# A change to a kernel

A Trainium2 kernel in raw Bass. Each change is traced through the code before it is run; then its result is given, and at the end why.

## The inputs

From the reference program:

~~~python
D_MODEL = 1024
BATCH = 1
SEQ = 512
DEPTH = 1
CHUNK = 64
MIX_WIDTH = D_MODEL
POOL_WIDTH = D_MODEL // 2
POOL_GROUPS = 4
POOL_GROUP_DIM = POOL_WIDTH // POOL_GROUPS
POOL_WINDOWS = (2, 4, 8, 16)
GDN_WIDTH = MIX_WIDTH - POOL_WIDTH
GDN_HEADS = 4
GDN_HEAD_DIM = GDN_WIDTH // GDN_HEADS
CONV_WIDTH = 4
D_FF = 4 * D_MODEL
EPS = 1e-6
IN_WIDTH = POOL_WIDTH + 4 * GDN_WIDTH + 2 * GDN_HEADS
DEPTH_2 = 2
N_MIXERS = 2
NEG_INF = -1e30
FORCE_SCORE = 1e9
N_HEADS = 16
HEAD_DIM = 64
N_KV_GROUPS = 4
HEADS_PER_GROUP = N_HEADS // N_KV_GROUPS
ATTN_WIDTH = N_HEADS * HEAD_DIM
KV_WIDTH = N_KV_GROUPS * HEAD_DIM
CMP_BLOCK = 32
CMP_STRIDE = 16
CMP_HIDDEN = 256
SEL_BLOCK = 64
SEL_TOPK = 16
WINDOW = 512
Q_BLOCK = 64
NSA_IN = ATTN_WIDTH + 6 * KV_WIDTH + 3 * N_HEADS + ATTN_WIDTH
SSM_WIDTH = D_MODEL
SSM_GROUP = 16
SSM_GROUPS = SSM_WIDTH // SSM_GROUP
SSM_STATE = 64
SCAN_CHUNK = 128
DT_MIN = 1e-3
DT_MAX = 1e-1
_drawn_inputs = setup_inputs
def setup_inputs(seed=0):
    out = dict(first_inputs(seed))
    for name, value in second_inputs(seed + 1).items():
        if name != "x":
            out[name + "_2"] = value
    return out
def setup_inputs(seed=0):
    import zlib
    import numpy as np
    out = dict(_drawn_inputs(seed))
    spreads = {}
    factors = {'norm_mix': 3.092,
     'gdn_norm': 7.112,
     'norm_mlp': 3.416,
     'l0_norm_2': 7.109,
     'l0_cmp_k_pe_2': 8.0,
     'l0_cmp_v_pe_2': 34.094,
     'l1_norm_2': 27.38,
     'l1_log_dt_2': 83.176,
     'l1_lambda_re_2': 200.0,
     'l1_lambda_im_2': 70.744,
     'l1_b_re_2': 139.92,
     'l1_b_im_2': 133.24,
     'l1_c_re_2': 130.688,
     'l1_c_im_2': 111.784,
     'final_norm_2': 23.804}
    for name, (base, spread) in spreads.items():
        noise = np.random.default_rng([zlib.crc32(name.encode()), seed]).standard_normal(out[name].shape)
        drawn = base * np.exp(spread * noise) if base else spread * noise
        out[name] = __import__('jax').numpy.asarray(drawn.astype(out[name].dtype))
    for name, factor in factors.items():
        out[name] = (out[name] * factor).astype(out[name].dtype)
    return out
~~~

## The kernel

This version passes the check below. Parts that the changes do not touch are left out, as marked.

~~~python
import numpy as np
import concourse.bass as bass
from concourse import mybir
from contextlib import ExitStack
STOP = 99
D = 1024
T = 512
KT = D // 128
TT = T // 128
EPS = 1e-6
NEG = -1e30
NHG = 4
CH = 64
NCH = T // CH
FT = 4 * D // 128
PAD = 16
PW = T + PAD
# ... lines 18 to 22 left out
NCMP = (T - CMPB) // CMPS + 1
# ... lines 24 to 28 left out
NPAIR = SG // 2
SLOTS = dict(inp=20, out=8, up0=16, down0=16, up1=16, down1=16, nsa=16, val=4, zed=8, nout=8, sin=16, glu=16, sout=8)
TILES = dict(inp=20, out=8, up0=16, down0=8, up1=16, down1=8, nsa=16, val=4, zed=8, nout=8, sin=16, glu=16, sout=8)
def bases(counts):
    at, out = 0, {}
# ... lines 34 to 37 left out
SLOT0, NSLOT = bases(SLOTS)
# ... lines 39 to 51 left out
def build(nc, A, scratch, out_dram):
# ... lines 53 to 58 left out
    with ctx:
        def sb(name, shape):
            return ctx.enter_context(nc.sbuf_tensor(name, shape, f32))
        def sem(name):
            return ctx.enter_context(nc.semaphore(name))
        f32r = mybir.dt.float32r
        plan = [nc.sbuf_base + -nc.sbuf_base % 64]
        def place(name, shape, dtype=f32, over=None, at=0):
            size = 4 * int(np.prod(shape[1:]))
            if over is None:
                start = plan[0]
                plan[0] += size + -size % 64
            else:
                start = PLACE[over] + at
            PLACE[name] = start
            return nc.alloc_sbuf_tensor_at(name, shape, dtype, offset=start)
        PLACE = {}
        KB = 1024
        hT = place("hT", [128, KT, T])
        uT = place("uT", [128, KT, T])
        mixT = place("mixT", [128, KT, T])
        uH = place("uH", [128, KT, T], f32r, over="uT")
        uL = place("uL", [128, KT, T], f32r, over="mixT")
        RING_FF = 4
        RING = 4
        raw = place("raw", [128, RING, 512])
        wh = place("wh", [128, RING, 512], f32r)
        wl = place("wl", [128, RING, 512], f32r)
        bigA = place("bigA", [128, 16704])
        bigB = place("bigB", [128, 16384])
# ... lines 89 to 100 stand in the diff
            return consts[:, a:a + CONST_W[name]]
        def param(name):
            a = PARAM_AT[name]
            return params[:, a:a + PARAM_W[name]]
        def view(t, at, *dims):
            n = int(np.prod(dims))
            v = t[:, at:at + n]
            if len(dims) == 2:
                return v.rearrange("p (a b) -> p a b", b=dims[1])
            if len(dims) == 3:
                return v.rearrange("p (a b c) -> p a b c", b=dims[1], c=dims[2])
            return v
        uflat = uT[:, :, :].rearrange("p a b -> p (a b)")
        ident, ones = const("ident"), const("ones")
        projT = view(bigA, 0, 20, PW)
        qkvT = view(bigA, 20 * PW, 12, T)
        GA = TT * NHG * 128
        arr = [view(bigB, i * GA, TT, NHG * 128) for i in range(8)]
        brr = [view(bigA, 4 * PW + i * GA, TT, NHG * 128) for i in range(3)]
        urr = [view(uflat, i * GA, TT, NHG * 128) for i in range(2)]
        dec, kd, kbe, vb, Mm, aiT, Aa, Xx = arr
        A2, A2T, A4 = brr
        A4T, Rr = urr
        kcT, val, AT, A8, Yy, Bm32, Bm64, aS = kbe, vb, Xx, Aa, A2, A2T, A4, A2
        gB = Mm
        abS = small[:, 0:32].rearrange("p (t c) -> p t c", c=8)
        w_ab = small[:, 32:96]
        gx, ga, ge, gl, gg, bta, gc, eg, ekd, beg = (small[:, 96 + 16 * i:112 + 16 * i] for i in range(10))
        nalog = small[:, 256:272]
        egl = small[:, 272:304]
# ... lines 131 to 137 stand in the diff
        pooled = view(bigB, 4096, 4, T)
        eps_ap, one_ap, zero_ap = small[:, 304:305], small[:, 305:306], small[:, 307:308]
        nsT = view(bigA, 0, 16, T)
        zsT = view(bigA, 8192, KT, T)
        vtok = view(bigA, 12288, TT, 512)
        relu, squared = view(bigB, 8192, 4, T), view(bigB, 10240, 4, T)
        swapped = view(bigB, 8192, 4, T)
        blk = [view(bigB, 10240 + 1984 * i, NG, CMPB // 2, NCMP) for i in range(2)]
        kcmp = view(bigA, 16320, 2, NCMP)
        vcmp = bigA[0:NCMP, 16384:16384 + NG * DH]
        w1 = [bigB[:, 0:4096], bigB[:, 4096:8192]]
        w2 = [bigB[:, 14208:14336], bigB[:, 14336:14464]]
        w_gate = bigB[:, 14464:14848]
        hid = [view(bigB, 14848 + 248 * i, 2, NG, NCMP) for i in range(2)]
# ... lines 152 to 161 left out
        UNITS = [(t, half, qt) for t in range(KT) for half in range(2) for qt in range(TT)]
# ... lines 163 to 166 left out
        yF = view(bigB, 8192, KT, T)
        yD = view(bigB, 12288, KT, T)
        ptab = ([view(bigA, 12288 + 288 * i, 9, NPAIR) for i in range(2)]
                + [view(consts, CONST_AT["dist"] + 288 * i, 9, NPAIR) for i in range(2)])
        pk = [bigA[:, 13440 + 32 * i:13472 + 32 * i] for i in range(16)]
        BWT = [view(bigB, 4096 * i, NPAIR, 128) for i in range(2)]
        Tm = view(bigB, 4096, SG // 2, 128)
        Kl = bigB[0:SC, 0:4096].rearrange("p (g c) -> p g c", c=128)
        Eri = [view(bigB, 8192 + 2048 * i, NPAIR, NC8) for i in range(2)]
        tmpS = [bigB[:, 12288 + 1024 * i:13312 + 1024 * i] for i in range(2)]
        rho = view(bigB, 12288, NPAIR, NC8)
        rot = [bigB[:, 2048 * i:2048 * i + 2048] for i in range(2)]
        bc = [view(bigB, 14336 + 512 * i, NPAIR, SC) for i in range(4)]
        CA = [view(uflat, 0, NPAIR, 128), view(mixT[:, :, :].rearrange("p a b -> p (a b)"), 0, NPAIR, 128)]
        mag = view(bigA, 13952, 9, NPAIR)
# ... lines 182 to 193 stand in the diff
        cs_sub = sem("cmp_max_subtracted")
        cs_mm, cs_x, cs_exp, cs_p, cs_t, cs_ev = (sem(f"cmp_{n}") for n in
                                                  ("scores", "shifted", "exp", "probs", "transposed", "probsT"))
        ds_ready = sem("slopes_ready")
        at_qk, at_s, at_m, at_e, at_p, at_t, at_ev, at_v, at_o = (sem(f"att_{n}") for n in
# ... lines 199 to 208 left out
        t_zero, t_in = sem("lag_matrix_zero"), sem("lag_matrix_filled")
        y_mm, y_ev, y_stored, y_in, y_d, y_act, y_g = (sem(f"y_{n}") for n in (
            "product", "evicted", "stored", "regrouped", "skip", "gelu", "split"))
        glu_s, glu_m, glu_lead, glu_o = sem("glu_sigmoid"), sem("glu_gated"), sem("glu_lead"), sem("glu_out")
        y_lead = sem("y_lead")
# ... lines 214 to 220 stand in the diff
        half_used = sem("half_used")
        x_full, x_lead = sem("x_full"), sem("x_lead")
        tile_evicted = sem("tile_evicted")
        rms_sq, rms_sum, rms_std, rms_out = sem("rms_squares"), sem("rms_sum"), sem("rms_std"), sem("rms_out")
        dvc = sem("dve_chain")
        acc_ = sem("act_chain")
        pads0 = sem("pads_zero")
        ab_ready, ab_copied = sem("ab_ready"), sem("ab_copied")
        pooled_done, pool_mm, pool_out = sem("pooled"), sem("pool_product"), sem("pool_out")
        conv_step, conv_silu = sem("conv_step"), sem("conv_silu")
        l2_sq, l2_sum, l2_std, l2_out = sem("l2_squares"), sem("l2_sum"), sem("l2_std"), sem("l2_out")
        gate_a, gate_b = sem("gate_scalar_engine"), sem("gate_vector_engine")
        gate_mm = sem("gate_cumsum")
        row_mm, row_dec, row_exp, dec_exp = sem("row_sums"), sem("row_masked"), sem("row_exp"), sem("decay_ready")
        qd_done = sem("q_decayed")
# ... lines 236 to 244 stand in the diff
        ROUNDS = ["attn", "attnT", "ktok", "vtok", "gram", "AT", "A2", "A2T", "R2", "A4", "A4T", "R4",
                  "A8", "R8", "X32", "Y32", "R32", "X64", "Y64", "R64", "val", "kcT"]
        def hd(x, tt, h):
            return x[:, tt, h * 128:(h + 1) * 128]
        @block.sync
        def _(sp):
            for j in range(RING):
                sp.dma_start(raw[:, j, :], A["wstream"][j]).then_inc(half_loaded[j], 16)
            with sp.Fori(1, LIM // RING) as m:
                for j in range(RING):
                    sp.wait_ge(half_split, m * RING + j - RING + 1)
                    sp.dma_start(raw[:, j, :], A["wstream"][m * RING + j]).then_inc(half_loaded[j], 16)
            if STOP < 99:
                for q in (s_wab, s_wpool, s_param, s_const):
                    sp.wait_ge(q, 16)
        @block.tensor
        def _(pe):
            u_parts = (uH, uL)
# ... lines 263 to 267 left out
            def product(out, left, right, first, last):
                (lh, ll), (rh, rl) = left, right
                pe.matmul(out, lh, rh, start=first, stop=False)
                pe.matmul(out, lh, rl, start=False, stop=False)
                return pe.matmul(out, ll, rh, start=False, stop=last)
            def half_slot(out, n, j, right, first, last, ready=None):
                pe.wait_ge(half_split, n + 1)
                for k in range(4):
                    if ready is not None:
                        pe.wait_ge(ready[0], ready[1] + k + 1)
# ... lines 278 to 280 left out
            def tile_group(name, m, x, first=False, ready=None):
                for t in range(4):
                    if not first:
                        pe.wait_ge(tile_evicted, m * 4 + TILE0[name] + t - 3)
                    for h in range(2):
                        half_slot(ps[:, t, :], m * 8 + 2 * SLOT0[name] + 2 * t + h, (2 * t + h) % RING,
                                  lambda k: (x[0][:, h * 4 + k, :], x[1][:, h * 4 + k, :]), h == 0, h == 1,
                                  (ready[0], ready[1] + 4 * h) if ready is not None and t == 0 else None)
            def linear(name, x=(uH, uL), first=False, ready=None):
                tile_group(name, 0, x, first=first, ready=ready)
                with pe.Fori(1, TILES[name] // 4) as m:
                    tile_group(name, m, x)
            pe.wait_ge(s_const, 16)
            rms_pe(0)
# ... lines 295 to 306 stand in the diff
                pe.wait_ge(pooled_done, g + 1)
                pe.wait_ge(tile_evicted, TILES["inp"])
                pe.matmul(ps[:, g, :], w_pool[:, g, :], pooled[:, g, :], start=True, stop=True).then_inc(pool_mm, 1)
            for i in range(8):
                pe.wait_ge(l2_sq, i + 1)
                if i < 1:
# ... lines 313 to 319 stand in the diff
            pe.matmul(ps[:, 0, 16:32], const("block"), gg, start=True, stop=True)
            for c in range(2):
                i = pe.matmul(ps[:, 0, 32 + 16 * c:48 + 16 * c], const("half")[:, 128 * c:128 * c + 128], gg,
                              start=True, stop=True)
            i.then_inc(gate_mm, 1)
            for tt in range(TT):
# ... lines 326 to 328 left out
                for h in range(NHG):
# ... lines 330 to 332 left out
            if STOP <= 2:
# ... lines 334 to 364 left out
            for r, name in enumerate(ROUNDS):
                for tt in range(TT):
                    if r:
                        pe.wait_ge(rnd_ev, 4 * (r - 1) + tt + 1)
                    for h in range(NHG):
# ... lines 370 to 376 left out
            if STOP <= 3:
                return
            pe.wait_ge(rnd_ev, 4 * len(ROUNDS))
            pe.wait_ge(qd_done, TT)
            for c in range(NCH):
# ... lines 382 to 397 stand in the diff
                    o = ps[:, 5 + 2 * half, h * CH:(h + 1) * CH]
                    pe.matmul(o, S[:, h * 128:(h + 1) * 128], qkvT[:, h, c * CH:(c + 1) * CH], start=True, stop=False)
                    i = pe.matmul(o, vnew[P, h * 128:(h + 1) * 128],
                                  aiT[P, tt, h * 128 + 64 * half:h * 128 + 64 * half + 64], start=False, stop=True)
                i.then_inc(sc_o, 1)
            for h in range(NHG):
# ... lines 404 to 411 stand in the diff
                pe.wait_ge(ff_room, RING_FF + FT // 2 * (part + 1))
                with pe.Fori(0, 2) as m:
                    for t in range(4):
                        pe.wait_ge(tile_evicted, m * 4 + TILE0[f"down{part}"] + t - 3)
                        for h in range(4):
                            half_slot(ps[:, t, :], m * 16 + 2 * SLOT0[f"down{part}"] + 4 * t + h, h,
# ... lines 418 to 420 left out
            if STOP <= 4:
                return
            linear("nsa", ready=(rms_out, 3 * KT))
            pe.wait_ge(tile_evicted, TILE0["val"])
            for k in range(KT):
                pe.wait_ge(half_split, 2 * SLOT0["val"] + k + 1)
                for tt in range(TT):
                    tok = slice(tt * 128, (tt + 1) * 128)
# ... lines 429 to 440 stand in the diff
            pe.wait_ge(s_w1, 32)
            for x in range(2):
                pe.wait_ge(blk_done, x + 1)
                for ht in range(2):
                    for l in range(CMPB // 2):
# ... lines 446 to 451 left out
            for half in range(2):
                for ht in range(2):
                    i = pe.matmul(ps[64 * half:64 * half + 64, 7, 0:2 * NCMP], w2[0][:, ht * 64:(ht + 1) * 64],
# ... lines 455 to 464 left out
            for tt in range(TT):
                if tt >= 2:
                    pe.wait_ge(cs_x, tt - 1)
                for t in range(KT):
                    for half in range(2):
                        P = slice(64 * half, 64 * half + 64)
# ... lines 471 to 483 left out
            def scores(u):
                t, half, qt = UNITS[u]
                P = slice(64 * half, 64 * half + 64)
# ... lines 487 to 493 left out
            def turn(u):
                t, half, qt = UNITS[u]
# ... lines 496 to 502 left out
            def values(u):
                t, half, qt = UNITS[u]
# ... lines 505 to 550 left out
            def lag_kernel(m):
                if m >= 2:
                    pe.wait_ge(k_ev, m - 1)
                for q in range(4):
                    for half in range(2):
                        pair = m * 4 + q
                        P = slice(64 * half, 64 * half + 64)
# ... lines 558 to 565 left out
            def chunk_outputs(m):
                if m >= 2:
                    pe.wait_ge(y_ev, m - 1)
                for q in range(8):
                    for half in range(2):
                        pair = m * 8 + q
                        g = 2 * pair + half
                        P = slice(64 * half, 64 * half + 64)
# ... lines 574 to 601 left out
        def _(act):
# ... lines 603 to 610 left out
            act.dma_start(w_ab, A["w_ab"]).then_inc(s_wab, 16)
            act.dma_start(bigB[:, 0:512], A["w_pool"]).then_inc(s_wpool, 16)
            def rms_act(n):
                for k in range(KT):
                    act.activation(uT[:, k, :], hT[:, k, :], ACT.Square).then_inc(rms_sq, 1)
                act.wait_ge(rms_sum, n + 1)
                act.activation(rms[:, :], ps[:, 4, :], ACT.Sqrt, scale=1.0 / D, bias=eps_ap).then_inc(rms_std, 1)
            full = [0]
            def lead(dst):
                n = full[0]
                full[0] += 1
                act.wait_ge(x_full, n + 1)
                act.activation(dst, xs[:, n % 2, :], ACT.Copy).then_inc(x_lead, 1)
            act.wait_ge(s_x, 16)
            act.wait_ge(pads0, 3)
            rms_act(0)
            for k in range(KT):
                lead(uH[:, k, :])
            def evict(name, lo, hi, f):
                with act.Fori(lo // 4, hi // 4) as m:
# ... lines 631 to 651 stand in the diff
                    act.wait_ge(l2_out, i - 1)
                act.activation(l2n[:, i % 2, :], ps[:, 4 + i % 2, :], ACT.Sqrt, bias=eps_ap).then_inc(l2_std, 1)
            act.wait_ge(gate_b, 1)
            own(act.activation(ge, ga, ACT.Exp, scale=-1.0))
            act.activation(gl, ge, ACT.Ln, bias=one_ap).then_inc(gate_a, 1)
# ... lines 657 to 660 left out
            act.activation(egl, ps[:, 0, 32:64], ACT.Exp).then_inc(gate_a, 1)
            act.activation(ekd, gl, ACT.Exp).then_inc(gate_a, 1)
            for tt in range(TT):
                act.wait_ge(row_dec, tt + 1)
                for h in range(NHG):
                    i = act.activation(hd(dec, tt, h), hd(dec, tt, h), ACT.Exp, bias=gc[:, tt * 4 + h:tt * 4 + h + 1])
                i.then_inc(dec_exp, 1)
# ... lines 668 to 673 stand in the diff
                act.wait_ge(sc_o, c + 1)
                src = ps[:, 5 + 2 * (c % 2), 0:NHG * CH].rearrange("p (h c) -> p h c", c=CH)
                act.activation(gdnO[:, :, c * CH:(c + 1) * CH], src, ACT.Copy).then_inc(sc_oe, 1)
            act.wait_ge(sc_oe, NCH)
            sq = urr[1].rearrange("p a b -> p (a b)")
            for h in range(NHG):
                act.activation(sq[:, h * T:(h + 1) * T], gdnO[:, h, :], ACT.Square).then_inc(go_sq, 1)
# ... lines 681 to 688 stand in the diff
                act.dma_start(w1[x], A[f"cmp_{n}_w1"]).then_inc(s_w1, 16)
                act.dma_start(w2[x], A[f"cmp_{n}_w2"]).then_inc(s_w2, 16)
            act.dma_start(w_gate, A["w_gate"]).then_inc(s_wgate, 16)
            for k in range(KT):
                lead(uH[:, k, :])
            for part in range(2):
                name = f"up{part}"
                if part:
                    act.wait_ge(tile_evicted, TILE0[name])
                with act.Fori(0, FT // 8) as m:
                    for j in range(4):
                        act.wait_ge(half_used, m * 8 + 2 * SLOT0[name] + 2 * j + 2)
                        act.activation(relu[:, j, :], ps[:, j, :], ACT.Relu).then_inc(tile_evicted, 1)
                        act.wait_ge(tile_evicted, m * 4 + TILE0[name] + j + 1)
                        act.wait_ge(ff_room, m * 4 + part * FT // 2 + j + 1)
                        act.activation(squared[:, j, :], relu[:, j, :], ACT.Square).then_inc(ff_sq, 1)
                        act.wait_ge(ff_sq, m * 4 + part * FT // 2 + j + 1)
                        act.activation(ffH[:, m * 4 + j, :], squared[:, j, :], ACT.Copy).then_inc(ff_lead, 1)
# ... lines 707 to 716 left out
            act.wait_ge(half_used, 2 * SLOT0["val"] + KT)
            for tt in range(TT):
                act.activation(vtok[:, tt, :], ps[:, tt, :], ACT.Copy).then_inc(tile_evicted, 1)
            act.wait_ge(g_mm, 1)
            act.activation(small[:, 308:500], ps[:, 5, 0:192], ACT.Sigmoid).then_inc(g_out, 1)
            act.wait_ge(tile_evicted, TILE0["nsa"] + 16)
# ... lines 723 to 736 left out
            for n in range(16):
                act.wait_ge(cs_t, n + 1)
                tt, b = n // 4, n % 4
                act.activation(pcT[:, b * 4:b * 4 + 4, tt * 128:(tt + 1) * 128],
                               ps[0:NCMP, 4 + n % 2, :].rearrange("p (h q) -> p h q", q=128), ACT.Copy).then_inc(cs_ev, 1)
            for n in range(len(UNITS) + 2):
                if n < len(UNITS):
                    t, half, qt = UNITS[n]
                    W = (qt + 1) * 128
                    act.wait_ge(at_m, n + 1)
                    for b in range(2):
                        i = act.activation(prob[:, n % 3, b, 0:W], prob[:, n % 3, b, 0:W], ACT.Exp,
                                           bias=anmax[:, n % 3, b:b + 1], accum_out=asum[:, n % 3, b:b + 1])
                    i.then_inc(at_e, 1)
                if n >= 2:
# ... lines 752 to 756 left out
                    act.activation(probT[:, u % 3, :, 0:W], ps[:, 4:6, 0:W], ACT.Copy).then_inc(at_ev, 1)
# ... lines 758 to 770 left out
            act.activation(pk[7], pk[5], ACT.Sin, scale=0.5).then_inc(ssm_a, 1)
            act.wait_ge(tile_evicted, TILE0["nout"] + 8)
# ... lines 773 to 775 left out
            def store_b(c):
                for ri in range(2):
                    for q in range(2):
                        act.wait_ge(bt_mm, c * 4 + ri * 2 + q + 1)
                        act.activation(BWT[ri].rearrange("p g c -> p (g c)")[:, (c * 8 + q * 4) * 128:(c * 8 + q * 4 + 4) * 128],
                                       ps[:, 4 + q, :], ACT.Copy).then_inc(bt_ev, 1)
# ... lines 782 to 796 left out
            for n in range(8):
                q, ri = n // 2, n % 2
                act.wait_ge(w_mm, n + 1)
                act.activation(wri[ri].rearrange("p g c -> p (g c)")[:, q * 512:(q + 1) * 512], ps[:, 4 + n % 2, :], ACT.Copy).then_inc(w_ev, 1)
            act.wait_ge(rot_in, 1)
            def store_kernel(m):
                act.wait_ge(k_mm, m + 1)
                n = m % 4
                act.activation(Kl[:, n * 8:n * 8 + 8, :].rearrange("p (q h) c -> p h q c", h=2),
                               ps[0:SC, m % 2 * 2:m % 2 * 2 + 2, :].rearrange("p h (q c) -> p h q c", c=128),
                               ACT.Copy).then_inc(k_ev, 1)
            def fill_lags(part):
                act.wait_ge(k_ev, (part + 1) * 4)
                for j in range(FR):
                    act.dma_start(Tm[112 - 16 * j:128 - 16 * j, :, 16 * j:128], Kl[:, :, 0:128 - 16 * j]).then_inc(t_in, 16)
            def store_y(part):
                for m in range(2 * part, 2 * part + 2):
                    act.wait_ge(y_mm, m + 1)
                    act.activation(uc[:, m * 16:m * 16 + 16, :].rearrange("p (q h) c -> p h q c", h=2),
                                   ps[:, 4 + m % 2 * 2:6 + m % 2 * 2, :].rearrange("p h (q c) -> p h q c", c=NC8),
                                   ACT.Copy).then_inc(y_ev, 1)
                act.wait_ge(y_ev, 2 * part + 2)
                act.dma_start(scratch["y"][part], uc[:, part * 32:part * 32 + 32, :]).then_inc(y_stored, 16)
            def load_y(part):
                act.wait_ge(y_stored, 16 * part + 16)
# ... lines 822 to 826 left out
            def gelu(part):
                for k in range(4 * part, 4 * part + 4):
# ... lines 829 to 831 left out
                    act.activation(uH[:, k, :], yD[:, k, :], ACT.Copy).then_inc(y_lead, 1)
# ... lines 833 to 848 left out
            with act.Fori(0, 4) as m:
                for x in range(2):
                    act.wait_ge(half_used, m * 8 + 2 * SLOT0["glu"] + 4 * x + 4)
                    act.wait_ge(tile_evicted, m * 4 + TILE0["glu"] + 2 * x - 2)
                    act.activation(sg[:, x, :], ps[:, 2 * x + 1, :], ACT.Sigmoid).then_inc(glu_s, 1)
                for x in range(2):
                    act.wait_ge(glu_m, m * 2 + x + 1)
                    act.activation(mH[:, m * 2 + x, :], gprod[:, x, :], ACT.Copy).then_inc(glu_lead, 1)
# ... lines 857 to 862 left out
        def _(pool):
            def split_weights(lo, hi):
                hi = min(hi, LIM)
                if hi <= lo:
                    return
                with pool.Fori(lo // RING, hi // RING) as m:
                    for j in range(RING):
                        pool.wait_ge(half_loaded[j], m * 16 + 16)
                        if lo:
                            pool.wait_ge(half_used, m * RING + j - RING + 1)
                        pool.tensor_tensor(wh[:, j, :], raw[:, j, :], zero_ap.to_broadcast([128, 512]), ALU.add).then_inc(half_lead, 1)
                        pool.wait_ge(half_lead, m * RING + j + 1)
                        pool.tensor_tensor(wl[:, j, :], raw[:, j, :], wh[:, j, :].bitcast(f32), ALU.subtract).then_inc(half_split, 1)
            pool.memset(projT[:, :, 0:PAD], 0.0).then_inc(pads0, 1)
            pool.memset(eps_ap, EPS).then_inc(pads0, 1)
# ... lines 878 to 886 stand in the diff
            for n in range(NH):
                t, half = n // 2, n % 2
                if n >= 2:
                    pool.wait_ge(at_s, 4 * (n - 1))
                pool.tensor_scalar(dsl[:, n % 2, :], const("dist"), const("slope")[:, half * 8 + t:half * 8 + t + 1], 0.0,
                                   ALU.mult, ALU.add).then_inc(ds_ready, 1)
            split_weights(2 * SLOT0["nout"] + RING, 2 * SLOT0["glu"])
            pool.wait_ge(tables, 1)
            pool.wait_ge(half_used, 2 * SLOT0["glu"])
            for c in range(4):
                gs = slice(16 + c * 4, 20 + c * 4)
# ... lines 898 to 912 left out
        def _(dve):
# ... lines 914 to 919 left out
            def rest(dst, leading):
                n = split[0]
                split[0] += 1
                dve.wait_ge(x_lead, n + 1)
                return dve.tensor_tensor(dst, xs[:, n % 2, :], leading.bitcast(f32), ALU.subtract)
            def rms_dve(n, weight, dst):
                dve.wait_ge(rms_std, n + 1)
                own(dve.reciprocal(rms[:, :], rms[:, :]))
                for k in range(KT + 1):
                    if k < KT:
                        if dst is None:
# ... lines 931 to 934 left out
                            i.then_inc(x_full, 1)
# ... lines 936 to 939 left out
                    if k and dst is None:
                        rest(uL[:, k - 1, :], uH[:, k - 1, :]).then_inc(rms_out, 1)
            def residual(name):
                with dve.Fori(0, 2) as m:
                    for j in range(4):
                        per = 2 * SLOTS[name] // TILES[name]
                        dve.wait_ge(half_used, (m * 4 + j + 1) * per + 2 * SLOT0[name])
                        dve.tensor_tensor(hT[:, m * 4 + j, :], hT[:, m * 4 + j, :], ps[:, j, :], ALU.add).then_inc(tile_evicted, 1)
# ... lines 948 to 967 left out
            with dve.Fori(0, 12) as n:
# ... lines 969 to 971 left out
                dve.tensor_scalar(y, projT[:, n + 4, PAD - 3:PW - 3], cw[:, bass.ds(n * CONV, 1)], None, ALU.mult).then_inc(conv_step, 1)
                for i in range(1, CONV):
                    dve.wait_ge(conv_step, n * 4 + i)
                    dve.scalar_tensor_tensor(y, projT[:, n + 4, PAD - 3 + i:PW - 3 + i], cw[:, bass.ds(n * CONV + i, 1)], y,
                                             ALU.mult, ALU.add).then_inc(conv_step, 1)
            dve.wait_ge(ab_ready, 1)
# ... lines 978 to 997 left out
            dve.tensor_tensor(gl, ps[:, 0, 16:32], gc, ALU.subtract).then_inc(gate_b, 1)
# ... lines 999 to 1001 left out
            for tt in range(TT):
                dve.wait_ge(row_mm, tt + 1)
                dve.scalar_tensor_tensor(dec[:, tt, :].rearrange("p (h c) -> p h c", c=128),
                                         ps[:, 4 + tt, :].rearrange("p (h c) -> p h c", c=128), -1.0, mneg,
                                         ALU.mult, ALU.add).then_inc(row_dec, 1)
# ... lines 1007 to 1014 left out
            for r, name in enumerate(ROUNDS):
                for tt in range(TT):
# ... lines 1017 to 1051 left out
                    elif name == "A8":
                        dve.tensor_copy(A8[:, tt, :], p)
                        i = masked(Bm64, tt, "low64")
                    else:
                        dst = {"A2": A2, "A2T": A2T, "A4": A4, "X32": Xx, "X64": Xx, "Y32": Yy, "Y64": Yy,
                               "val": val, "kcT": kcT}[name]
                        i = dve.tensor_copy(dst[:, tt, :], p)
                    i.then_inc(rnd_ev, 1)
                if name == "attn":
                    dve.wait_ge(row_exp, TT)
                    for tt in range(TT):
                        q = qkvT[:, 0:4, tt * 128:(tt + 1) * 128]
# ... lines 1064 to 1100 stand in the diff
            for part in range(2):
                with dve.Fori(0, FT // 8) as m:
                    for j in range(4):
                        dve.wait_ge(ff_lead, m * 4 + part * FT // 2 + j + 1)
                        dve.tensor_tensor(ffL[:, m * 4 + j, :], squared[:, j, :], ffH[:, m * 4 + j, :].bitcast(f32),
                                          ALU.subtract).then_inc(ff_room, 1)
                residual(f"down{part}")
            rms_dve(2, "norm_final", hT)
            rms_dve(3, "l0_norm", None)
            if STOP <= 4:
                return
            dve.wait_ge(swapped_in, 8 * 16)
            for x, name in enumerate(("kpe", "vpe")):
                for g in range(NG):
                    for par in range(2):
                        P = slice(64 * par, 64 * par + 64)
# ... lines 1117 to 1131 left out
            for tt in range(TT):
                cols = slice(tt * NCMP, (tt + 1) * NCMP)
# ... lines 1134 to 1136 left out
                dve.tensor_tensor(two, two, ps[:, tt % 2 * 2:tt % 2 * 2 + 2, 0:8 * NCMP], ALU.add).then_inc(cs_x, 1)
                dve.wait_ge(cs_x, tt + 1)
                own(dve.tensor_reduce(cm, pc[tt], AX.X, ALU.max))
                dve.tensor_tensor(pc[tt], pc[tt], wide(cm), ALU.subtract).then_inc(cs_sub, 1)
            for tt in range(TT):
                cols = slice(tt * NCMP, (tt + 1) * NCMP)
# ... lines 1143 to 1149 left out
            def shift(u):
                t, half, qt = UNITS[u]
# ... lines 1152 to 1164 left out
            def weigh(u):
                t, half, qt = UNITS[u]
# ... lines 1167 to 1173 left out
            def finish(t):
# ... lines 1175 to 1177 left out
                dve.tensor_tensor(xs[:, t % 2, :], ps[:, 6 + t % 2, :], zsT[:, t, :], ALU.mult).then_inc(x_full, 1)
            def finish_rest(t):
                rest(uL[:, t, :], uH[:, t, :]).then_inc(at_o, 1)
# ... lines 1181 to 1289 left out
            dve.wait_ge(half_used, 2 * SLOT0["sin"] + 32)
            for c in range(2):
# ... lines 1292 to 1301 left out
                dve.tensor_tensor(o[1], tv[0], tv[1], ALU.subtract).then_inc(ca_done, 1)
# ... lines 1303 to 1314 left out
            dve.tensor_tensor(wf[1], wf[1], rot[0], ALU.subtract).then_inc(rot_in, 1)
# ... lines 1316 to 1323 left out
            dve.tensor_tensor(wf[1], wf[1], Ef[1], ALU.add).then_inc(x_done, 1)
            for part in range(2):
                dve.wait_ge(y_in, (part + 1) * 32 * 16)
                if part:
                    dve.wait_ge(k_mm, 8)
                for k in range(4 * part, 4 * part + 4):
# ... lines 1330 to 1332 left out
                    dve.scalar_tensor_tensor(o, u_, param("d_skip")[:, k:k + 1], y_, ALU.mult, ALU.add).then_inc(y_d, 1)
                for k in range(4 * part, 4 * part + 4):
                    dve.wait_ge(y_lead, k + 1)
                    dve.tensor_tensor(uL[:, k, :], yD[:, k, :], uH[:, k, :].bitcast(f32), ALU.subtract).then_inc(y_g, 1)
            with dve.Fori(0, 4) as m:
                for x in range(2):
                    dve.wait_ge(glu_s, m * 2 + x + 1)
                    dve.tensor_tensor(gprod[:, x, :], ps[:, 2 * x, :], sg[:, x, :], ALU.mult).then_inc(tile_evicted, 2)
                    dve.wait_ge(tile_evicted, m * 4 + TILE0["glu"] + 2 * x + 2)
                    dve.tensor_tensor(gprod[:, x, :], gprod[:, x, :], szT[:, m * 2 + x, :], ALU.mult).then_inc(glu_m, 1)
                for x in range(2):
                    dve.wait_ge(glu_lead, m * 2 + x + 1)
                    dve.tensor_tensor(mL[:, m * 2 + x, :], gprod[:, x, :], mH[:, m * 2 + x, :].bitcast(f32),
                                      ALU.subtract).then_inc(glu_o, 1)
# ... lines 1347 to 1349 left out
def constants():
# ... lines 1351 to 1366 left out
    tok = p[:, :, None] + 128 * np.arange(TT)[None, :, None]
# ... lines 1368 to 1381 left out
def lay_out(i):
    a = {}
    w_in = i["w_in"][0]
    nsa = i["l0_w_in_2"]
# ... lines 1386 to 1392 left out
    val = v_both.reshape(4, 2, 128, 512).transpose(0, 2, 1, 3).reshape(4, 128, 1024)
# ... lines 1394 to 1410 left out
    pair = lambda v: v.reshape(NPAIR, 128, -1).transpose(1, 0, 2).reshape(128, -1)
# ... lines 1412 to 1443 left out
~~~

## The check

Each version is built for the chip and then run in the instruction-level simulator with its race detector on. The run must end, and the outputs must be finite and agree with the reference within bounds. A version can fail by a data race, a semaphore race, a deadlock, NaN or inf, wrong values, a read of memory that it has not written, or a refusal by the build. The simulator fills memory that was never written with NaN and refuses most reads of bytes that still belong to an earlier tile.

## Change 1, to the kernel above

~~~diff
--- before.py
+++ after.py
@@ -89,12 +89,14 @@
         ffH = place("ffH", [128, FT // 2, T], f32r, over="bigA")
         ffL = place("ffL", [128, FT // 2, T], f32r, over="bigA", at=32 * KB)
         mH = place("mH", [128, KT, T], f32r, over="bigB")
-        mL = place("mL", [128, KT, T], f32r, over="bigB", at=16 * KB)
+        mL = place("mL", [128, KT, T], f32r, over="bigB", at=32 * KB)
         consts = place("const_table", [128, NCONST])
         params = place("param_table", [128, NPARAM])
         rms = place("rms", [128, T])
         xs = place("xs", [128, 2, T])
         small = place("small", [128, 704])
+        wabH, wabL = place("wabH", [128, 64], f32r), place("wabL", [128, 64], f32r)
+        wgH, wgL = (place(n, [128, 384], f32r, over="bigB", at=4 * (15360 + 384 * i)) for i, n in enumerate(("wgH", "wgL")))
         ps = ctx.enter_context(nc.psum_tensor("ps", [128, 8, 512], f32))
         def const(name):
             a = CONST_AT[name]
@@ -131,7 +133,7 @@
         Sst = view(mixT[:, :, :].rearrange("p a b -> p (a b)"), 4 * T, 2, 512)
         vnew = mixT[:, 6, :]
         l2n = mixT[:, 4:6, :]
-        sqb = urr
+        sq_qk = view(bigB, 12288, 8, T)
         gdnO = view(uflat, 0, NHG, T)
         w_pool = view(bigB, 0, 4, 128)
         ptmp = [bigB[:, 1024:1024 + PW], bigB[:, 2048:2048 + PW]]
@@ -182,12 +184,12 @@
         mag8 = small[:, 308:340]
         rK = [small[:, 340 + 32 * i:372 + 32 * i] for i in range(6)]
         baS = [bigA[:, 14240 + 1024 * i:15264 + 1024 * i] for i in range(2)]
-        sg = view(bigB, 8192, 2, T)
-        gprod = view(bigB, 9216, 2, T)
+        sg = view(bigB, 4096, 2, T)
+        gprod = view(bigB, 5120, 2, T)
         s_w1 = sem("cmp_w1_loaded")
         swapped_in = sem("halves_swapped")
         s_w2 = sem("cmp_w2_loaded")
-        s_wgate = sem("w_gate_loaded")
+        s_wgate, wgate_split = sem("w_gate_loaded"), sem("w_gate_split")
         g_mm, g_out = sem("gate_product"), sem("gates_ready")
         blk_done, cmp_h, cmp_act, cmp_mm, cmp_out = (sem(f"compress_{n}") for n in
                                                      ("windows", "hidden", "silu", "product", "ready"))
@@ -214,7 +216,7 @@
         s_x = sem("x_loaded")
         s_const = sem("consts_loaded")
         s_param = sem("params_loaded")
-        s_wab = sem("w_ab_loaded")
+        s_wab, wab_split = sem("w_ab_loaded"), sem("w_ab_split")
         s_wpool = sem("w_pool_loaded")
         half_loaded = [sem(f"half{j}_loaded") for j in range(RING)]
         half_lead, half_split = sem("half_lead"), sem("half_split")
@@ -236,9 +238,9 @@
         rnd_mm, rnd_ev = sem("round_product"), sem("round_evicted")
         sc_k, sc_v, sc_u, sc_s, sc_o, sc_oe = (sem(f"scan_{n}") for n in
                                               ("k_state", "v_new", "update", "state", "out", "out_copied"))
-        go_sq, go_sum, go_std, go_out = sem("gdn_squares"), sem("gdn_sum"), sem("gdn_std"), sem("gdn_out")
+        go_sq, go_sum, go_std = sem("gdn_squares"), sem("gdn_sum"), sem("gdn_std")
         ff_sq, ff_lead, ff_room = sem("ff_squared"), sem("ff_lead"), sem("ff_places_freed")
-        m_split = sem("mixed_split")
+        m_lead, m_split = sem("mixed_lead"), sem("mixed_split")
         out_done = sem("out_written")
         LIM = {1: 40, 2: 40, 3: 40, 4: 184, 5: 256}.get(STOP, 2 * NSLOT)
         block = ctx.enter_context(nc.Block())
@@ -295,12 +297,12 @@
             linear("inp", first=True, ready=(rms_out, 0))
             if STOP <= 1:
                 return
-            pe.wait_ge(s_wab, 16)
+            pe.wait_ge(wab_split, 2)
             for tt in range(TT):
                 for k in range(KT):
-                    for part in range(2):
-                        i = pe.matmul(ps[:, 5, tt * 8:(tt + 1) * 8], u_parts[part][:, k, tt * 128:(tt + 1) * 128].bitcast(f32),
-                                      w_ab[:, k * 8:(k + 1) * 8], start=k == 0 and part == 0, stop=k == KT - 1 and part == 1)
+                    tok = slice(tt * 128, (tt + 1) * 128)
+                    i = product(ps[:, 5, tt * 8:(tt + 1) * 8], (uH[:, k, tok], uL[:, k, tok]),
+                                (wabH[:, k * 8:(k + 1) * 8], wabL[:, k * 8:(k + 1) * 8]), k == 0, k == KT - 1)
             i.then_inc(ab_ready, 1)
             pe.wait_ge(s_wpool, 16)
             for g in range(4):
@@ -313,7 +315,7 @@
                     pe.wait_ge(ab_copied, 1)
                 if i >= 2:
                     pe.wait_ge(l2_std, i - 1)
-                pe.matmul(ps[:, 4 + i % 2, :], ones, uT[:, i, :], start=True, stop=True).then_inc(l2_sum, 1)
+                pe.matmul(ps[:, 4 + i % 2, :], ones, sq_qk[:, i, :], start=True, stop=True).then_inc(l2_sum, 1)
             pe.wait_ge(gate_b, 2)
             pe.wait_ge(pool_out, 4)
             pe.matmul(ps[:, 0, 0:16], const("cumsum"), gg, start=True, stop=True)
@@ -382,16 +384,18 @@
                 tt, half = c // 2, c % 2
                 P = slice(64 * half, 64 * half + 64)
                 S = Sst[:, c % 2, :]
-                pe.wait_ge(sc_s, c + 1)
-                for h in range(NHG):
-                    i = pe.matmul(ps[P, 4, h * 128:(h + 1) * 128], kcT[:, tt, h * 128 + 64 * half:h * 128 + 64 * half + 64],
-                                  S[:, h * 128:(h + 1) * 128], start=True, stop=True)
-                i.then_inc(sc_k, 1)
-                pe.wait_ge(sc_v, c + 1)
-                for h in range(NHG):
-                    i = pe.matmul(ps[:, 6, h * 128:(h + 1) * 128], kd[P, tt, h * 128:(h + 1) * 128],
-                                  vnew[P, h * 128:(h + 1) * 128], start=True, stop=True)
-                i.then_inc(sc_u, 1)
+                for pair in range(2):
+                    pe.wait_ge(sc_s, 2 * c + pair + 1)
+                    for h in (2 * pair, 2 * pair + 1):
+                        i = pe.matmul(ps[P, pair, h * 128:(h + 1) * 128], kcT[:, tt, h * 128 + 64 * half:h * 128 + 64 * half + 64],
+                                      S[:, h * 128:(h + 1) * 128], start=True, stop=True)
+                    i.then_inc(sc_k, 1)
+                for pair in range(2):
+                    pe.wait_ge(sc_v, 2 * c + pair + 1)
+                    for h in (2 * pair, 2 * pair + 1):
+                        i = pe.matmul(ps[:, 2 + pair, h * 128:(h + 1) * 128], kd[P, tt, h * 128:(h + 1) * 128],
+                                      vnew[P, h * 128:(h + 1) * 128], start=True, stop=True)
+                    i.then_inc(sc_u, 1)
                 if c >= 2:
                     pe.wait_ge(sc_oe, c - 1)
                 for h in range(NHG):
@@ -404,8 +408,7 @@
                 pe.wait_ge(go_sq, h + 1)
                 pe.matmul(ps[:, h, :], ones, urr[1].rearrange("p a b -> p (a b)")[:, h * T:(h + 1) * T],
                           start=True, stop=True).then_inc(go_sum, 1)
-            pe.wait_ge(m_split, KT)
-            linear("out", x=(mH, mL))
+            linear("out", x=(mH, mL), ready=(m_split, 0))
             rms_pe(1)
             for part in range(2):
                 linear(f"up{part}", ready=(rms_out, KT) if part == 0 else None)
@@ -429,12 +432,12 @@
                     i = product(ps[:, tt, :], (uH[:, k, tok], uL[:, k, tok]), (wh[:, k % RING, :], wl[:, k % RING, :]),
                                 k == 0, k == KT - 1)
                 i.then_inc(half_used, 1)
-            pe.wait_ge(s_wgate, 16)
+            pe.wait_ge(wgate_split, 2)
             for tt in range(TT):
                 for k in range(KT):
-                    for part in range(2):
-                        i = pe.matmul(ps[:, 5, tt * 48:(tt + 1) * 48], u_parts[part][:, k, tt * 128:(tt + 1) * 128].bitcast(f32),
-                                      w_gate[:, k * 48:(k + 1) * 48], start=k == 0 and part == 0, stop=k == KT - 1 and part == 1)
+                    tok = slice(tt * 128, (tt + 1) * 128)
+                    i = product(ps[:, 5, tt * 48:(tt + 1) * 48], (uH[:, k, tok], uL[:, k, tok]),
+                                (wgH[:, k * 48:(k + 1) * 48], wgL[:, k * 48:(k + 1) * 48]), k == 0, k == KT - 1)
             i.then_inc(g_mm, 1)
             linear("zed")
             pe.wait_ge(g_out, 1)
@@ -631,21 +634,22 @@
                     for j in range(4):
                         act.wait_ge(half_used, m * 8 + 2 * SLOT0[name] + 2 * j + 2)
                         f(m * 4 + j, ps[:, j, :]).then_inc(tile_evicted, 1)
-            evict("inp", 0, 16, lambda n, p: act.activation(projT[:, n, PAD:PW], p, ACT.Copy))
+            def silu_convolved(lo):
+                with act.Fori(lo, lo + 4) as n:
+                    act.wait_ge(conv_step, n * 4 + 4)
+                    act.activation(qkvT[:, n, :], qkvT[:, n, :], ACT.Silu).then_inc(conv_silu, 1)
+                    if lo < 8:
+                        act.wait_ge(conv_silu, n + 1)
+                        act.activation(sq_qk[:, n, :], qkvT[:, n, :], ACT.Square).then_inc(l2_sq, 1)
+            evict("inp", 0, 12, lambda n, p: act.activation(projT[:, n, PAD:PW], p, ACT.Copy))
+            silu_convolved(0)
+            evict("inp", 12, 16, lambda n, p: act.activation(projT[:, n, PAD:PW], p, ACT.Copy))
+            silu_convolved(4)
             evict("inp", 16, 20, lambda n, p: act.activation(projT[:, n, PAD:PW], p, ACT.Silu))
-            if STOP <= 1:
-                return
-            with act.Fori(0, 12) as n:
-                act.wait_ge(conv_step, n * 4 + 4)
-                act.activation(qkvT[:, n, :], qkvT[:, n, :], ACT.Silu).then_inc(conv_silu, 1)
+            silu_convolved(8)
             for g in range(4):
                 act.wait_ge(pool_mm, g + 1)
                 act.activation(mixT[:, g, :], ps[:, g, :], ACT.Copy, scale=param("pool_scale")[:, g:g + 1]).then_inc(pool_out, 1)
-            act.wait_ge(conv_silu, 8)
-            act.wait_ge(ab_ready, 1)
-            act.wait_ge(conv_silu, 12)
-            for i in range(8):
-                act.activation(uT[:, i, :], qkvT[:, i, :], ACT.Square).then_inc(l2_sq, 1)
             for i in range(8):
                 act.wait_ge(l2_sum, i + 1)
                 if i >= 2:
@@ -668,6 +672,10 @@
             for tt in range(TT):
                 act.wait_ge(row_mm, tt + 1)
                 act.activation(A4T[:, tt, :], ps[:, 4 + tt, :], ACT.Exp).then_inc(row_exp, 1)
+            act.wait_ge(rnd_ev, 4 * (ROUNDS.index("gram") + 1))
+            act.wait_ge(pool_out, 4)
+            for g in range(4):
+                act.activation(mH[:, g, :], mixT[:, g, :], ACT.Copy).then_inc(m_lead, 1)
             if STOP <= 3:
                 return
             for c in range(NCH):
@@ -681,8 +689,8 @@
             for h in range(NHG):
                 act.wait_ge(go_sum, h + 1)
                 act.activation(qkvT[:, h, :], ps[:, h, :], ACT.Sqrt, scale=1.0 / 128, bias=eps_ap).then_inc(go_std, 1)
-            for k in range(KT):
-                lead(mH[:, k, :])
+            for h in range(NHG):
+                lead(mH[:, 4 + h, :])
             act.wait_ge(tile_evicted, TILE0["out"] + 8)
             rms_act(1)
             for x, n in enumerate("kv"):
@@ -878,9 +886,23 @@
             pool.memset(one_ap, 1.0).then_inc(pads0, 1)
             pool.memset(zero_ap, 0.0).then_inc(pads0, 1)
             pool.wait_ge(pads0, 4)
+            def split_small(loaded, done, w, parts):
+                pool.wait_ge(loaded, 16)
+                pool.tensor_copy(parts[0][:, :], w).then_inc(done, 1)
+                pool.wait_ge(done, 1)
+                pool.tensor_tensor(parts[1][:, :], w, parts[0][:, :].bitcast(f32), ALU.subtract).then_inc(done, 1)
             split_weights(0, RING)
-            split_weights(RING, 2 * 20)
-            split_weights(2 * 20, 2 * SLOT0["nout"] + RING)
+            split_weights(RING, 2 * 12)
+            split_small(s_wab, wab_split, w_ab, (wabH, wabL))
+            split_weights(2 * 12, 2 * SLOT0["out"] + RING)
+            for g in range(4):
+                pool.wait_ge(m_lead, g + 1)
+                if g == 0:
+                    pool.wait_ge(rnd_ev, 4 * (ROUNDS.index("A8") + 1))
+                pool.tensor_tensor(mL[:, g, :], mixT[:, g, :], mH[:, g, :].bitcast(f32), ALU.subtract).then_inc(m_split, 1)
+            split_weights(2 * SLOT0["out"] + RING, 2 * SLOT0["nsa"])
+            split_small(s_wgate, wgate_split, w_gate, (wgH, wgL))
+            split_weights(2 * SLOT0["nsa"], 2 * SLOT0["nout"] + RING)
             if STOP <= 4:
                 return
             pool.wait_ge(cmp_act, 2)
@@ -1064,37 +1086,39 @@
                         dve.tensor_tensor(q, q, A4T[:, tt, :].rearrange("p (h c) -> p h c", c=128), ALU.mult).then_inc(qd_done, 1)
             if STOP <= 3:
                 return
-            dve.memset(Sst[:, 0, :], 0.0).then_inc(sc_s, 1)
+            dve.memset(Sst[:, 0, :], 0.0).then_inc(sc_s, 2)
             for c in range(NCH):
                 tt, half = c // 2, c % 2
                 P = slice(64 * half, 64 * half + 64)
-                dve.wait_ge(sc_k, c + 1)
-                if c >= 2:
-                    dve.wait_ge(sc_o, c - 1)
-                dve.tensor_tensor(vnew[P, :], val[P, tt, :], ps[P, 4, :], ALU.subtract).then_inc(sc_v, 1)
-                dve.wait_ge(sc_u, c + 1)
-                if c >= 1:
-                    dve.wait_ge(sc_o, c)
-                for h in range(NHG):
-                    i = dve.scalar_tensor_tensor(Sst[:, (c + 1) % 2, h * 128:(h + 1) * 128], Sst[:, c % 2, h * 128:(h + 1) * 128],
-                                                 egl[:, half * 16 + tt * 4 + h:half * 16 + tt * 4 + h + 1],
-                                                 ps[:, 6, h * 128:(h + 1) * 128], ALU.mult, ALU.add)
-                i.then_inc(sc_s, 1)
-            dve.wait_ge(sc_s, NCH + 1)
+                for pair in range(2):
+                    cols = slice(256 * pair, 256 * pair + 256)
+                    dve.wait_ge(sc_k, 2 * c + pair + 1)
+                    if c >= 2 and pair == 0:
+                        dve.wait_ge(sc_o, c - 1)
+                    dve.tensor_tensor(vnew[P, cols], val[P, tt, cols], ps[P, pair, cols], ALU.subtract).then_inc(sc_v, 1)
+                for pair in range(2):
+                    dve.wait_ge(sc_u, 2 * c + pair + 1)
+                    if c >= 1 and pair == 0:
+                        dve.wait_ge(sc_o, c)
+                    for h in (2 * pair, 2 * pair + 1):
+                        i = dve.scalar_tensor_tensor(Sst[:, (c + 1) % 2, h * 128:(h + 1) * 128], Sst[:, c % 2, h * 128:(h + 1) * 128],
+                                                     egl[:, half * 16 + tt * 4 + h:half * 16 + tt * 4 + h + 1],
+                                                     ps[:, 2 + pair, h * 128:(h + 1) * 128], ALU.mult, ALU.add)
+                    i.then_inc(sc_s, 1)
+            dve.wait_ge(sc_s, 2 * (NCH + 1))
             dve.wait_ge(sc_o, NCH)
             for h in range(NHG):
                 dve.wait_ge(go_std, h + 1)
                 own(dve.reciprocal(qkvT[:, h, :], qkvT[:, h, :]))
                 own(dve.scalar_tensor_tensor(gdnO[:, h, :], gdnO[:, h, :], param("gdn_norm"), qkvT[:, h, :], ALU.mult, ALU.mult))
-                dve.tensor_tensor(mixT[:, 4 + h, :], gdnO[:, h, :], projT[:, 16 + h, PAD:PW], ALU.mult).then_inc(go_out, 1)
-            dve.wait_ge(go_out, NHG)
-            for k in range(KT + 1):
-                if k < KT:
-                    if k >= 2:
-                        dve.wait_ge(m_split, k - 1)
-                    dve.tensor_copy(xs[:, k % 2, :], mixT[:, k, :]).then_inc(x_full, 1)
-                if k:
-                    rest(mL[:, k - 1, :], mH[:, k - 1, :]).then_inc(m_split, 1)
+                if h >= 2:
+                    dve.wait_ge(m_split, 4 + h - 1)
+                dve.tensor_tensor(xs[:, h % 2, :], gdnO[:, h, :], projT[:, 16 + h, PAD:PW], ALU.mult).then_inc(x_full, 1)
+                if h >= 1:
+                    if h == 1:
+                        dve.wait_ge(m_split, 4)
+                    rest(mL[:, 3 + h, :], mH[:, 3 + h, :]).then_inc(m_split, 1)
+            rest(mL[:, 7, :], mH[:, 7, :]).then_inc(m_split, 1)
             residual("out")
             rms_dve(1, "norm_mlp", None)
             dve.memset(small[:, 306:307], 0.0).then_inc(ff_room, RING_FF)
~~~

### Trace

1. Hunks in order.
 - mL moves to bigB byte 32K (floats 8192..12288). wabH/wabL are added, and wgH/wgL sit on bigB 15360..16128.
 - q/k squares move to sq_qk, bigB 12288..16384.
 - sg/gprod move to bigB 4096..6144.
 - New semaphores are wgate_split, wab_split and m_lead; go_out is gone.
 - PE: w_ab and w_gate products become three-part f32r; the l2 sums read sq_qk.
 - PE scan: pairs of heads, states in banks 0/1, updates in banks 2/3 (were 4 and 6).
 - PE "out": the wait on m_split 8 becomes `ready=(m_split, 0)`.
 - Act: silu and squares are interleaved with evictions. mH rows 0..3 are written early, and rows 4..7 come by lead.
 - Pool: split_small twice, mL rows 0..3 mid-way.
 - DVE: the scan in pairs, and a gdn tail that feeds xs directly.

2. Front of the kernel. silu_convolved(0) handles n=0..3, (4) handles 4..7, (8) handles 8..11, and l2_sq reaches 8, as PE expects. The square waits `conv_silu, n + 1`, which covers the in-place silu. Could act block on conv_step while DVE needs more evictions? Conv rows n+4 are 4..7 for the first group, with 12 tiles evicted; the DVE waits before them are left out, so this stays open. The removed `act.wait_ge(ab_ready, 1)` protected uT from the squares. Squares no longer go there, and later writers of uT follow row_mm, which PE issues after the w_ab products.

3. v rows 8..11: l2_sq no longer implies they are ready. PE waits `pool_out, 4`, whose increments act issues after silu_convolved(8). The Trainium skill states that ScalarE is strict FIFO, so this order holds.

4. Weights. Pool splits halves 0..3, 4..23, then w_ab, then 24..43, since 2*SLOT0["out"]+RING = 44. The last of these waits half_used 40, which "inp" supplies. Then come mL rows 0..3, halves 44..183, w_gate, and 184..243. All bounds divide by 4. wab_split goes 1 then 2, and PE waits 2. The tensor_copy into f32r is a legal Pool SBUF operation by form; the Trainium skill does not say how it rounds.

5. Overlays. mH rows 0..3 (floats 0..2048) replace dec after the gram round. mL rows 0..3 (8192..10240) replace Mm after A8, where `masked(Bm64, tt, "low64")` is printed. Other dec and Mm readers are left out. mH rows 4..7 lie on kd and mL rows 4..7 on aiT, both written only after the scan. In glu, sg/gprod lie on Tm, whose reads PE issues before the glu products; mL lies on yF, read by DVE before y_d. wgH starts at 15360, above hid's end 15344.

6. Scan counts. The memset brings sc_s to 2. Chunk 0 waits 1 and 2, chunk 1 waits 3 and 4, chunk 7 waits 15 and 16. DVE ends at 2+16 = 18 and waits 18. Bank 0 rewritten in chunk 1 needs sc_s 3, after both vnew reads of chunk 0. Banks 2/3 rewritten in chunk c+1 need sc_v, which DVE issues after the updates of chunk c. vnew reuse in chunk 2 waits sc_o 1. Sst reuse waits sc_o c. Inside the loop the order holds.

7. Leaving the scan: who orders the last reads of banks 2 and 3? DVE's chunk 7 updates read `ps[:, 2 + pair, ...]` and increment sc_s to 17 and 18. PE waits sc_s only up to 16. PE next writes `ps[:, h, :]` for h=0..3 after `pe.wait_ge(go_sq, h + 1)`. go_sq comes from act, which waited sc_oe 8, itself from sc_o 8. None of these passes through DVE's chunk 7 updates. So PE's h=2 and h=3 writes are unordered against DVE's reads of the same banks. The old update bank 6 was outside 0..3, so the move made this conflict. Banks 0 and 1 are covered by sc_v 16.

8. Entering "out": the removed line is `pe.wait_ge(m_split, KT)`. It also implied that every go_std had been produced, so act had finished `act.activation(qkvT[:, h, :], ps[:, h, :], ACT.Sqrt...)`. What replaces it for tile 0, bank 0? half_slot waits half_split 41, then m_split 1..4. Pool raised those four in the rounds, from mixT rows 0..3. tile_group also waits tile_evicted 20+0-3 = 17, met since "inp". Nothing waits go_std 1.

9. So after the fourth go_sum matmul, PE may start `ps[:, 0, :]` with start=True while act still has the Sqrt of bank 0 to read. Act's wait is on go_sum 1, which gives matmul-before-Sqrt only. The second half of tile 0 waits m_split 5, which needs DVE's head 0 and hence go_std 1, but four matmul groups have written bank 0 by then. Banks 1..3 come after m_split 8 and are safe. The Trainium skill (PSUM) says that two engines on one bank and quadrant are not arbitrated and raise a collision, with reads returning wrong data.

10. Tail of gdn: DVE waits m_split 4 at h=1 before its first own increment, so 5..8 are in order. At h=2 it waits 5, and rest(0) has read xs[0]. x_full continues from 8, so act's parity n % 2 agrees with h % 2. Only the bank accesses fail here.

11. SBUF growth is 512 bytes per partition. The table widths are left out, so no total can be formed.

12. Weighing: two unordered PSUM pairs stand on printed lines. These are DVE's last update reads of banks 2/3 against PE's squares sums, met first in program order, and act's Sqrt read of bank 0 against PE's first "out" product. Neither needs a hidden line to exist. The hidden conv waits are the lesser doubt. The forecast is that the race detector reports a data race around the end of the scan.

Verdict before the run: it fails with a data race (chance of passing: 6 in 100).

### Result

The version failed with a data race.

~~~text
PsumBankConflict: PSUM bank conflict (core 0): PE WRITE(ps) and the earlier DVE READ(ps) both use PSUM bank 2, partitions 0-31, and nothing orders them: the earlier instruction is DVE instruction #324 and engine PE is only synchronized with DVE instructions through #322.
Prior Instruction I-8927 : DVE TensorScalarPtr out=[dt.float32@mixT_51_set+2176:[[4096, 128], [1, 128]]] in=[dt.float32@mixT_51_set+2688:[[4096, 128], [1, 128]], dt.float32@small_67_set+301:[[704, 128], [1, 1]], dt.float32@ps_set+1152:[[4096, 128], [1, 128]]] op0=AluOpType.mult reverse0=False op1=AluOpType.add reverse1=False apply_transpose=False is_tensor_scalar_addr=False is_scalar_tensor_tensor=True is_tensor_tensor_scan=False negate_second_output=False  update:S[scan_state]++1
Current Instruction I-1165 :  PE Matmult wait:S[gdn_squares]>=3 out=[dt.float32@ps_set+1024:[[4096, 128], [1, 512]]] in=[dt.float32@uT_50_set+3072:[[4096, 128], [1, 512]], dt.float32@const_table_63_set+128:[[2120, 128], [1, 128]]] start_tensor_calc=True stop_tensor_calc=True tile_size=(128, 128) tile_position=(0, 0)  update:S[gdn_sum]++1
~~~

## Trying a fix

Step 7 holds: I-1165 (`gdn_squares` >= 3, h=2) writes bank 2, while I-8927, DVE #324, reads it unordered; PE knows DVE only through #322. Counts 17 and 18 of `sc_s` free banks 2 and 3. Steps 8 and 9 need `go_std` 1 before "out".

~~~diff
--- before.py
+++ after.py
@@ -407,6 +407,9 @@
             for h in range(NHG):
                 pe.wait_ge(go_sq, h + 1)
+                if h >= 2:
+                    pe.wait_ge(sc_s, 2 * NCH + h - 1)
                 pe.matmul(ps[:, h, :], ones, urr[1].rearrange("p a b -> p (a b)")[:, h * T:(h + 1) * T],
                           start=True, stop=True).then_inc(go_sum, 1)
+            pe.wait_ge(go_std, 1)
             linear("out", x=(mH, mL), ready=(m_split, 0))
             rms_pe(1)
~~~

The DVE increments 17 and 18 of `sc_s` follow its last reads of banks 2 and 3, and need only `sc_u` 16 and `sc_o` 7, so no cycle arises. `go_std` 1 follows the bank 0 Sqrt; `m_split` 8 covers banks 1 to 3. No space is added. The remaining risk is a later fault, such as the moved `mL` or the `wgH` and `wgL` overlays meeting a left-out reader; a pass is more likely. Chance of passing: 77 in 100.

The patched version passed the check.

The run confirms, for the check only, that both waits together leave no race and no deadlock; the patched version was not run on a chip. The patch cures the fault and keeps the paired scan and its banks. It gives up the overlap of the sums h=2 and h=3 with DVE's last updates, and of tile 0 of "out" with the first Sqrt. No run tested either wait alone, so the need for `pe.wait_ge(go_std, 1)` rests on the printed lines.

## Why change 1 failed

The rule, from the message and the Trainium skill's PSUM page, is that two engines on one bank and quadrant need ordering between them. Before the change the updates used bank 6, outside the banks 0 to 3 of the sums, and `pe.wait_ge(m_split, KT)` stood before "out". The skill says that a chip neither arbitrates nor stalls; there the overlap depends on timing and can give a collision error and wrong reads.

The trace in hindsight. The forecast was right. Step 7 decided it: it named the exit from the scan and the banks on which the check stopped. Steps 8 and 9 found a second pair, the Sqrt read of bank 0 against the first "out" product. No message shows it, but the printed waits support it, and the patched version orders it too. The pass settles, for the check only, the left-out conv waits of step 2, the left-out dec and Mm readers of step 5, and the unformed space total of step 11.

To carry over. When a loop's PSUM banks are renumbered, or an end-of-phase wait is loosened, list each engine's last access of each bank, in whichever trip it falls. Then check that the waits of the next engine to use the bank lead to the end of that access, directly or through other engines. A chain through another engine serves only if it leads to the end of that access, as `m_split` 8 does for the Sqrt reads of banks 1 to 3.
